# A change to a kernel

A Trainium2 kernel in raw Bass. Each change is traced through the code before it is run; then its result is given, and at the end why.

## The inputs

From the reference program:

~~~python
D_MODEL = 1024
BATCH = 1
SEQ = 512
DEPTH = 1
GRID_W = 64
CTX_LEN = 256
N_BRANCH = 4
MIX_WIDTH = D_MODEL // N_BRANCH
POOL_WINDOWS = (2, 4, 8, 16)
POOL_GROUPS = len(POOL_WINDOWS)
FNET_GROUPS = 4
HYENA_ORDER = 2
HYENA_BANDS = 16
HYENA_POS_DIM = 1 + 2 * HYENA_BANDS
HYENA_FILTER_HIDDEN = 64
HYENA_DECAY_TARGET = 1e-2
HYENA_FAST_DECAY = 0.3
HYENA_SLOW_DECAY = 1.5
HYENA_DECAY_SHIFT = 0.05
SHORT_CONV = 3
NA_HEAD_DIM = 64
NA_HEADS = MIX_WIDTH // NA_HEAD_DIM
NA_WIN_H = 8
NA_WIN_W = 16
FFN_HIDDEN = 2816
EPS = 1e-6
NEG_INF = -1e30
POOL_OFF = 0
FNET_OFF = POOL_OFF + MIX_WIDTH
HYENA_OFF = FNET_OFF + MIX_WIDTH
NA_OFF = HYENA_OFF + 3 * MIX_WIDTH
GATE_OFF = NA_OFF + 3 * MIX_WIDTH
IN_WIDTH = GATE_OFF + N_BRANCH * D_MODEL
N_MIXERS = 2
N_META = 16
FOX_HEADS = 16
FOX_HEAD_DIM = D_MODEL // FOX_HEADS
FOX_Q_BLOCK = 128
HGRN_EXPAND = 128
HGRN_HEADS = D_MODEL // HGRN_EXPAND
HGRN_DK = HGRN_EXPAND
HGRN_DV = D_MODEL // HGRN_HEADS
HGRN_CHUNK = 64
def setup_inputs(seed=0):
    out = dict(first_inputs(seed))
    for name, value in second_inputs(seed + 1).items():
        if name != "x":
            out[name + "_2"] = value
    return out
def setup_inputs(seed=0):
    import zlib
    import numpy as np
    out = dict(_drawn_inputs(seed))
    spreads = {}
    factors = {'ctx': 3.453,
     'b_mod': 4.329,
     'norm1_g': 8.0,
     'norm2_g': 7.646,
     'pool_scale': 8.0,
     'hyena_conv_b': 8.0,
     'hyena_filt_w1': 5.405,
     'hyena_filt_b1': 8.0,
     'hyena_filt_w2': 5.805,
     'hyena_filt_b2': 8.0,
     'hyena_filt_w3': 5.415,
     'hyena_filt_b3': 8.0,
     'hyena_freq': 8.0,
     'na_rpb': 8.0,
     'ffn_conv_b': 8.0,
     'attn_norm_2': 8.0,
     'ffn_norm_2': 3.906,
     'final_norm_2': 2.888,
     'fox_q_norm_2': 8.0,
     'fox_k_norm_2': 8.0}
    for name, (base, spread) in spreads.items():
        noise = np.random.default_rng([zlib.crc32(name.encode()), seed]).standard_normal(out[name].shape)
        drawn = base * np.exp(spread * noise) if base else spread * noise
        out[name] = jnp.asarray(drawn.astype(out[name].dtype))
    for name, factor in factors.items():
        out[name] = (out[name] * factor).astype(out[name].dtype)
    return out
~~~

## The kernel

This version passes the check below. Parts that the changes do not touch are left out, as marked.

~~~python
import math
import numpy as np
import concourse.bass as bass
from concourse import mybir
from concourse.alu_op_type import AluOpType as ALU
F32 = mybir.dt.float32
F32R = mybir.dt.float32r
ACT = mybir.ActivationFunctionType
AX = mybir.AxisListType
L = 512
NT = 528
ROW = 576
# ... lines 13 to 28 left out
class Tally:
# ... lines 30 to 36 left out
    def name(self, *key):
        self.value[key] = self.n
    def at(self, *key):
        return self.sem, self.value.get(key, 1) if self.counting else self.value[key]
    def last(self):
# ... lines 42 to 49 left out
class InOrder:
# ... lines 51 to 55 left out
    def act(self, o, i, f, key=(), bias=None, scale=1.0, accum=None):
        kw = {} if bias is None else {"bias": bias}
        if accum is not None:
            kw["accum_out"] = accum
        self.after_own()
        self.e.activation(o, i, f, scale=scale, **kw).then_inc(*self.done.to(*key))
    def tt(self, o, a, b, op, key=()):
        self.after_own()
        self.e.tensor_tensor(o, a, b, op).then_inc(*self.done.to(*key))
# ... lines 65 to 70 left out
    def stt(self, o, a, s, b, op0, op1, key=()):
        self.after_own()
        self.e.scalar_tensor_tensor(o, a, s, b, op0, op1).then_inc(*self.done.to(*key))
    def cp(self, o, a, key=()):
        self.after_own()
        self.e.tensor_copy(o, a).then_inc(*self.done.to(*key))
    def rcp(self, o, a, key=()):
        self.after_own()
        self.e.reciprocal(o, a).then_inc(*self.done.to(*key))
    def memset(self, o, v, key=()):
        self.after_own()
        self.e.memset(o, v).then_inc(*self.done.to(*key))
    def add_min(self, o, a, b, least, key=()):
        self.after_own()
        self.e.tensor_tensor_reduce(o, a, b, -1.0, 3.0e38, ALU.add, ALU.min, least).then_inc(*self.done.to(*key))
    def negmax(self, o, a, key=()):
        self.after_own()
        self.e.tensor_reduce(o, a, AX.X, ALU.max, negate=True).then_inc(*self.done.to(*key))
    def scan(self, o, a, b, key=()):
        self.after_own()
        self.e.tensor_tensor_scan(o, a, b, 0.0, ALU.mult, ALU.add).then_inc(*self.done.to(*key))
def build(nc, A, out):
# ... lines 93 to 96 left out
    PS = nc.alloc_psum_tensor("PS", [128, 4096], F32)
    def bank(b, n=512, p0=0, p1=128, off=0):
        return PS[p0:p1, b * 512 + off:b * 512 + off + n]
    pe, dve, acts, pool = (Tally(nc.alloc_semaphore(n)) for n in ("pe_done", "dve_done", "act_done", "pool_done"))
# ... lines 101 to 105 left out
    SM = sbt("SM", [128, 144], F32, 2880)
    CACT = sbt("CACT", [128, 16], F32, 3456)
    RST = sbt("RST", [128, 528], F32, 3520)
    FIX = 5632
    assert NV * 4 <= 960
    WS = sbt("WS", [128, 3, 2048], F32, FIX)
    WH = sbt("WH", [128, 2, 2048], F32R, FIX + 24 * U8)
    WL = sbt("WL", [128, 2, 2048], F32R, FIX + 40 * U8)
    WO = (FIX + 24 * U8, FIX + 40 * U8)
    XO = FIX + 56 * U8
    XHR = sbt("XH", [128, 8, ROW], F32R, XO)
    XLR = sbt("XL", [128, 8, ROW], F32R, XO + 32 * ROW)
    SQR = sbt("SQ", [128, 8, ROW], F32, XO + 32 * ROW)
    XH, XL, SQ = (t[:, :, ROW - NT:ROW] for t in (XHR, XLR, SQR))
    XHT, XLT, SQT = (t[:, :, ROW - L:ROW] for t in (XHR, XLR, SQR))
    ZO = XO + 64 * ROW
    HH = sbt("HH", [128, 22, L], F32R, ZO)
    HL = sbt("HL", [128, 22, L], F32R, ZO + 45056)
    X = sbt("X", [128, 8, L], F32, ZO + 90112)
    TO = ZO + 90112 + 16384
    T = [sbt(f"T{i}", [128, L], F32, TO + 2048 * i) for i in range(3)]
    assert base + TO + 6144 <= nc.sbuf_usable_end
    def zone(name, shape, dt, k):
        return sbt(name, shape, dt, ZO + int(k * U8))
# ... lines 130 to 157 left out
    HV = zone("HV", [128, 6, L], F32, 52)
# ... lines 159 to 189 left out
    NTP = [zone(f"NTP{i}", [128, 768], F32, 52 + 3 * i) for i in range(4)]
    AT = sbt("AT", [128, 4, 8], F32, 2880 + 256)
    NPT = [[zone(f"NPT0{j}", [128, 6, 2, 128], F32R, 24 + 6 * j) for j in range(2)],
# ... lines 193 to 196 left out
    MGH = zone("MGH", [128, 8, L], F32R, 16)
    MGL = zone("MGL", [128, 8, L], F32R, 32)
# ... lines 199 to 232 left out
    DECAYS = nc.dram_tensor("decays", (16, NT), F32, kind="Internal").ap()
# ... lines 234 to 236 left out
    VP = [room(f"VP{i}", [128, 5, 128], F32, 20.625 + 2.5 * i) for i in range(2)]
    SUMS = [room(f"SUMS{i}", [128, L], F32, 25.625 + 2 * i) for i in range(2)]
    E4 = zone("E4", [128, 2, 128], F32, 71.5)
# ... lines 240 to 245 stand in the diff
    SHIFTED = SM[:, 136:138]
    CA = CACT[:, :].rearrange("p (j k) -> p j k", j=2)
    MT = MODT[:, :].rearrange("p (m j) -> p m j", j=2)
    def vec(name, i=0, p0=0, p1=128):
        c = VOFF[name] + i
        return VT[p0:p1, c:c + 1]
# ... lines 252 to 257 left out
    w_in, w_mod, w_br, w_out = (rows(n) for n in ("w_in", "w_mod", "w_branch", "w_out"))
    w_up, w_dn, f_in, f_out = (rows(n) for n in ("ffn_w_up", "ffn_w_down", "fox_w_in", "fox_w_out"))
    u_in, u_out = (rows(n) for n in ("ffn_w_in", "ffn_w_out"))
    def cols(w, c, n, raw=False, k0=0, k1=8):
# ... lines 262 to 267 stand in the diff
    GATE = len(chunks)
    for dd in range(4):
        chunks += [cols(w_in, 2048 + b * 1024 + dd * 256, 256) for b in range(4)]
        chunks.append(cols(w_br, dd * 256, 256))
    OUT1 = len(chunks)
    chunks += [cols(w_out, 256 * i, 256) for i in range(4)]
    UP1 = len(chunks)
    chunks += [pairs(w_up, f) for f in range(22)]
    DN1 = len(chunks)
    chunks += [cols(w_dn, 128 * m, 128, k0=11 * h, k1=11 * h + 11) for m in range(8) for h in range(2)]
    FOXP = len(chunks)
    chunks += [cols(f_in, 256 * i, 256) for i in range(12)] + [cols(f_in, 4096, 16)]
    chunks += [cols(f_in, 256 * i, 256) for i in range(12, 16)]
# ... lines 281 to 287 stand in the diff
    RAW = 8
    ws_in = [nc.alloc_semaphore(f"ws_in{i}") for i in range(3)]
    def slot(j):
        return (j - (j > GATE)) % 3
    arrived, filled = [], [0, 0, 0]
    for j, c in enumerate(chunks):
        if j >= RAW:
# ... lines 295 to 301 stand in the diff
    def weights(j):
        nk, n = chunks[j][1:3]
        return tuple(w[:, place(j), 0:nk * n].rearrange("p (k n) -> p k n", k=nk) for w in (WH, WL))
    freed = {j: ("w", j - 2) for j in range(RAW + 2, NCH)}
    freed[PROJ] = ("w", 1)
    freed[PROJ + 1] = ("w", 3)
# ... lines 308 to 313 stand in the diff
            e.wait_ge(*dve.at("wl", GATE))
        if j in (GATE + 2, GATE + 3):
            e.wait_ge(*dve.at("na_max", 8 * (j - GATE) - 9))
        if j == UP1 + 3:
            e.wait_ge(*pe.at("shifted"))
        if j == OUT2 + 2:
            e.wait_ge(*pe.at("fx_scores", 13, 2))
        if j < RAW + 3:
# ... lines 322 to 327 stand in the diff
    def hi_chunk(a, j):
        if j >= NCH:
            return
        nk, n = chunks[j][1:3]
        a.e.wait_ge(ws_in[slot(j)], arrived[j])
        if j in freed:
            a.e.wait_ge(*pe.at(*freed[j]))
        a.act(WH[:, place(j), 0:nk * n], stage(j), ACT.Copy, key=("wh", j))
    def lo_chunk(v, j):
        if j >= NCH:
            return
        nk, n = chunks[j][1:3]
        w = WH[:, place(j), 0:nk * n].bitcast(F32)
        if j == OUT2 + 1:
            v.e.wait_ge(*pe.at("fx_scores", 15, 2))
        v.e.wait_ge(*acts.at("wh", j))
        v.tt(WL[:, place(j), 0:nk * n], stage(j), w, ALU.subtract, key=("wl", j))
    def hi_half(a, j, h):
        if h == 0:
            a.e.wait_ge(ws_in[slot(j)], arrived[j])
            a.e.wait_ge(*pe.at("gate_half", 2 * (j - GATE) - 1))
# ... lines 349 to 352 left out
    def lo_half(v, j, h):
        s = slice(1024 * h, 1024 * h + 1024)
        v.e.wait_ge(*acts.at("wh", j, h))
# ... lines 356 to 358 left out
    def mod_in_load(e, i):
        e.dma_start(MODW[i][:, :, :], w_mod[:, :, 256 * i:256 * i + 256]).then_inc(landing(f"mod_in{i}"), 16)
    LOADS = {}
    def landing(name):
        if name not in LOADS:
            LOADS[name] = nc.alloc_semaphore(f"ld_{name}")
        return LOADS[name]
    def landed(name, n=1):
        return landing(name), 16 * n
    def terms(w, wl, c, n=128, tok=(0, L), XX=(XHT, XLT), nk=8, k0=0):
        return [(w[:, k, c:c + n], wl[:, k, c:c + n], XX[0][:, k0 + k, tok[0]:tok[1]],
                 XX[1][:, k0 + k, tok[0]:tok[1]]) for k in range(nk)]
    def terms_t(w, wl, tok, XX=(XH, XL)):
        return [(XX[0][:, k, tok[0]:tok[1]], XX[1][:, k, tok[0]:tok[1]], w[:, k, :], wl[:, k, :]) for k in range(8)]
    def prod(e, o, trms, key=None, first=True, last=True):
        n = len(trms)
        for i, (lh, ll, rh, rl) in enumerate(trms):
            e.matmul(o, lh, rh, start=first and i == 0, stop=False)
            e.matmul(o, lh, rl, start=False, stop=False)
            ins = e.matmul(o, ll, rh, start=False, stop=last and i == n - 1)
        if key:
            ins.then_inc(*pe.to(*key))
# ... lines 381 to 385 left out
    def prod_by_rows(e, outs, trms, ready, key, between={}):
        for k in range(8):
            if k in between:
                between[k]()
            e.wait_ge(*ready(k))
            for o, tm in zip(outs, trms):
                lh, ll, rh, rl = tm[k]
                e.matmul(o, lh, rh, start=k == 0, stop=False)
                e.matmul(o, lh, rl, start=False, stop=False)
                ins = e.matmul(o, ll, rh, start=False, stop=k == 7)
        ins.then_inc(*pe.to(*key))
    def sums_pe(e, name, tile, n, start, stop, key, step=512):
        for i, x in enumerate(range(0, n, 128)):
            w = min(128, n - x)
            ins = e.matmul(bank(3, 1, p1=w, off=step * i), tile[:, x:x + w], ONE[:, 0:1], start=start, stop=stop)
        ins.then_inc(*pe.to(*key))
    def spread_pe(e, name, n):
        e.wait_ge(*dve.at(name, "diagonal"))
        w = min(128, n)
        e.matmul(bank(3, n), ONE[0:w, :], RST[0:w, 0:n], start=True, stop=True).then_inc(*pe.to(name, "spread"))
    def seven_pe(e, name, n):
        e.wait_ge(*dve.at(name, "sum", 6))
        sums_pe(e, name, T[2], n, True, False, (name, "sums", 6))
# ... lines 409 to 414 left out
    def square_act(a, name, k, src, n=L, tiles=T, direct=()):
        if k >= 3:
            if k - 2 in direct:
                a.e.wait_ge(*pe.at(name, "direct", k - 2))
            else:
                a.e.wait_ge(*dve.at(name, "sum", k - 2))
        a.act(tiles[2 if k == 0 else k % 2][:, 0:n], src, ACT.Square, key=(name, "square", k))
    def square_dve(v, name, k, n=L, tiles=T):
        if k == 0:
            return
        v.e.wait_ge(*acts.at(name, "square", k))
        v.tt(tiles[2][:, 0:n], tiles[2][:, 0:n], tiles[k % 2][:, 0:n], ALU.add, key=(name, "sum", k))
    def root_table_act(a):
        a.act(AT[:, 0, 7:8], ONE[:, 0:1], ACT.Sqrt)
    def root_act(a, name, n, step=512):
        w, nb = min(128, n), -(-n // 128)
        sums = PS[0:w, 1536:1536 + step * nb].rearrange("p (i c) -> p i c", c=step)[:, :, 0]
        a.e.wait_ge(*pe.at(name, "sums"))
        a.act(ST[0:w, 0:nb], sums, ACT.Sqrt, bias=SM[0:w, EPSC:EPSC + 1], scale=1.0 / D, key=(name, "root"))
    def diagonal_dve(v, name, n, before=None):
        w, nb = min(128, n), -(-n // 128)
        v.e.wait_ge(*acts.at(name, "root"))
        v.rcp(ST[0:w, 0:nb], ST[0:w, 0:nb])
        if before:
            v.e.wait_ge(*pe.at(before, "spread"))
        v.tt(RST[0:w, 0:w * nb].rearrange("p (i q) -> p i q", i=nb), ID[0:w, 0:w].unsqueeze(1).broadcast_to([w, nb, w]),
             ST[0:w, 0:nb].unsqueeze(2).broadcast_to([w, nb, w]), ALU.mult, key=(name, "diagonal"))
# ... lines 442 to 459 left out
    def xk(k):
        return X[:, k, :]
# ... lines 462 to 495 left out
    def filt3_pe(e, n):
        p, kind = divmod(n, 2)
# ... lines 498 to 506 left out
    def spectrum_pe(e, i):
        j, kind = divmod(i, 2)
# ... lines 509 to 521 left out
    def spectrum_act(a, i):
        j, kind = divmod(i, 2)
        a.e.wait_ge(*pe.at("spectrum", i, 0))
        a.act((KR, KI)[kind][:, 2 + j, :], bank(EVEN[i]), ACT.Copy, key=("spectrum", i))
    def spectrum_dve(v, i):
        j, kind = divmod(i, 2)
# ... lines 528 to 535 left out
        e.matmul(bank(0, p1=64), FW1[:, :], FT[:, :], start=True, stop=True).then_inc(*pe.to("filt1"))
# ... lines 537 to 540 left out
        e.matmul(bank(1, p1=64), FW2[:, :], FS1[0:64, :], start=True, stop=True).then_inc(*pe.to("filt2"))
# ... lines 542 to 567 left out
    def filt_dve(v, n):
        p, kind = divmod(n, 2)
# ... lines 570 to 580 left out
        sine_dve(v, bank(0, p1=64), "f_b1", 1)
        e.wait_ge(*pe.at("filt2"))
        e.wait_ge(*acts.at("sine", 1))
        sine_dve(v, bank(1, p1=64), "f_b2", 2)
# ... lines 585 to 653 left out
        for kind, op in ((0, ALU.add), (1, ALU.subtract)):
# ... lines 655 to 671 left out
        a.act(dst, src, ACT.Identity, bias=bias, scale=w1, key=key)
# ... lines 673 to 713 left out
        w, wl = weights(j)
# ... lines 715 to 827 left out
        src = HV if n == 0 else Z1
# ... lines 829 to 881 left out
        a.act(hi, full, ACT.Copy, key=key)
# ... lines 883 to 955 left out
        for hi, lo, full, what in ((Q1H, Q1L, Q1, "q_hi"), (K1H, K1L, K1, "k_hi")):
# ... lines 957 to 1047 left out
        hi, lo = NPT[g % 2]
# ... lines 1049 to 1076 left out
        w, wl = weights(j)
# ... lines 1078 to 1094 left out
        hi, lo = (z[:, 3 * x:3 * x + 3, n % 2, :] for z in NPT[(n // 2) % 2])
        return hi, lo, bank(3 + x, 384).rearrange("p (c q) -> p c q", q=128)
    def na_exp_act(a, n):
        tile, st = NTP[n % 4], AT[:, n % 4, :]
# ... lines 1099 to 1133 left out
    def na_max_dve(v, n):
        e = v.e
        h, i = n // 4, n % 4
        tile, st = NTP[n % 4], AT[:, n % 4, :]
# ... lines 1138 to 1145 left out
    def na_rcp_dve(v, n):
        st = AT[:, n % 4, :]
# ... lines 1148 to 1150 left out
    def na_dve(v):
        e = v.e
        na_rcp_dve(v, 0)
        for n in range(2, 21):
# ... lines 1155 to 1158 left out
            if 3 <= n < 19:
                for x in range(2):
                    hi, lo, src = na_parts(n - 3, x)
# ... lines 1162 to 1201 left out
    def gate_pe(e):
        drained = {n: acts.at("gate_raw", n) if n < 4 else acts.at("gate", n) for n in range(5)}
        for dd in range(4):
# ... lines 1205 to 1234 left out
            for x8 in range(8):
# ... lines 1236 to 1238 left out
                tm = [(w[:, 2 * b4 + x, 128 * m:128 * m + 128], wl[:, 2 * b4 + x, 128 * m:128 * m + 128],
# ... lines 1240 to 1311 left out
    def out1_pe(e):
        for i in range(4):
# ... lines 1314 to 1316 left out
            tm = [terms(w, wl, 128 * m, XX=(MGH, MGL)) for m in range(2)]
# ... lines 1318 to 1400 left out
    def up_pe(e, s, j0, norm, conv):
        for f in range(22):
            j = j0 + f
            w, wl = weights(j)
            e.wait_ge(*dve.at("wl", j))
            tm = [terms(w, wl, 128 * m, tok=(0, L)) for m in range(2)]
            if f == 0 and conv:
                e.wait_ge(*dve.at("out1", 5))
                raw = [terms(w, wl, 128 * m, XX=(GXH, GXL)) for m in range(2)]
                prod_by_rows(e, [up_bank(0), up_bank(1)], raw, lambda k: dve.at(norm, "raw_lo", k), (s, 1),
                             {2: lambda: eighth_pe(e, norm, L), 4: lambda: spread_pe(e, norm, L)})
            elif f == 0:
                prod_by_rows(e, [up_bank(0), up_bank(1)], tm, lambda k: dve.at(norm, "lo", k), (s, 1))
                e.wait_ge(*dve.at(norm, "sum", 7))
                sums_pe(e, norm, T[2], L, True, True, (norm, "sums"), step=1)
            elif f == 1 and conv:
                prod_by_rows(e, [up_bank(2), up_bank(3)], tm, lambda k: dve.at(norm, "lo", k), (s, 3))
            for m in range(2 if f > conv else 0):
                n = 2 * f + m
                if n >= 6 and n % 2 == 0:
                    e.wait_ge(*dve.at(s, "first", (n - 6) // 2))
                elif n >= 6:
                    e.wait_ge(*dve.at(s, "second", (n - 6) // 2))
                prod(e, up_bank(n), tm[m], (s, n))
                if n == 3 and not conv:
                    spread_pe(e, norm, L)
            pe.name("w", j)
    def up_act(a, s, j0, norm, conv):
        e = a.e
        for f in range(22):
            if f == 0 and not conv:
# ... lines 1432 to 1434 left out
                e.wait_ge(*pe.at(norm, "spread"))
                a.act(RST[:, 0:L], bank(3), ACT.Copy, key=(norm, "inverse"))
            elif f == 0:
                e.wait_ge(*pe.at(norm, "spread"))
# ... lines 1439 to 1446 left out
            if f >= 2 and conv:
                e.wait_ge(*dve.at(s, "lo", f - 2))
            if conv:
# ... lines 1450 to 1458 left out
                e.wait_ge(*dve.at(s, "first", f))
            else:
                e.wait_ge(*dve.at(s, "first", f))
# ... lines 1462 to 1466 left out
    def up_dve(v, s, j0, norm, conv):
        e = v.e
        for f in range(22):
            if f == 0 and not conv:
# ... lines 1471 to 1473 left out
                e.wait_ge(*acts.at(norm, "inverse"))
# ... lines 1475 to 1482 left out
            if conv and f == 0:
                e.wait_ge(*pe.at(s, 1))
                e.wait_ge(*acts.at(norm, "inverse"))
# ... lines 1486 to 1493 left out
            elif conv:
                e.wait_ge(*acts.at(s, "conv", f))
                conv3_dve(v, T[0][:, :], b1, vec("fconv_w", f), vec("fconv_w", 44 + f), (s, "second", f))
                e.wait_ge(*acts.at(s, "silu", f))
                v.tt(f1, f1, b0, ALU.mult, key=(s, "first", f))
            else:
                e.wait_ge(*pe.at(s, 2 * f + 1))
                v.tt(f1, b0, RST[:, 0:L], ALU.mult, key=(s, "first", f))
                v.tt(T[0][:, :], b1, RST[:, 0:L], ALU.mult)
                e.wait_ge(*acts.at(s, "silu", f))
                v.tt(f1, f1, T[0][:, :], ALU.mult, key=(s, "second", f))
            e.wait_ge(*acts.at(s, "hi", f))
            v.tt(HL[:, f, :], f1, HH[:, f, :].bitcast(F32), ALU.subtract, key=(s, "lo", f))
            if conv and f == META_AT:
# ... lines 1508 to 1513 stand in the diff
            if k >= 4:
                e.wait_ge(*dve.at(s, "x", k - 4))
            for h in range(2):
                j = j0 + 2 * k + h
                w, wl = weights(j)
                e.wait_ge(*dve.at("wl", j))
                if k == 0:
                    e.wait_ge(*dve.at(up, "lo", 11 * h + 10))
                if seven and k == 7 and h == 1:
                    seven_pe(e, seven, L)
# ... lines 1524 to 1552 stand in the diff
        for k in range(8):
            for h in range(2):
                hi_chunk(a, DN1 + 2 * k + h + 1)
            gained_act(a, "norm3", k)
            if k >= 2:
                a.e.wait_ge(*dve.at("norm3", "sum", k - 1))
            a.act((T[0] if k else T[2])[:, :], xk(k), ACT.Square, key=("normf", "square", k))
            a.act(T[1][:, :] if k else RST[:, 0:L], xk(k), ACT.Square, scale=vec("final_g", k), key=("norm3", "square", k))
# ... lines 1561 to 1585 left out
    def full_norm_dve(v, name, gain, before):
        diagonal_dve(v, name, L, before)
        v.e.wait_ge(*pe.at(name, "spread"))
        v.e.wait_ge(*acts.at(name, "gained", 6))
        v.tt(xk(0), xk(0), bank(3), ALU.mult, key=(name, "full", 0))
# ... lines 1591 to 1594 left out
        v.stt(xk(7), xk(7), vec(gain, 7), bank(3), ALU.mult, ALU.mult, key=(name, "full", 7))
    def roots_sums_pe(e):
        e.wait_ge(*dve.at("norm3", "sum", 7))
# ... lines 1598 to 1600 left out
        ins.then_inc(*pe.to("roots", "sums"))
    def roots_act(a):
        a.e.wait_ge(*pe.at("roots", "sums"))
# ... lines 1604 to 1614 left out
        for c, tile, what in ((4, T[0], "norm3"), (0, RST, "normf")):
            v.tt(tile[:, 0:L].rearrange("p (i q) -> p i q", i=4), ID[:, :].unsqueeze(1).broadcast_to([128, 4, 128]),
                 ST[:, c:c + 4].unsqueeze(2).broadcast_to([128, 4, 128]), ALU.mult, key=(what, "diagonal"))
    def roots_spread_pe(e, what):
        b, tile = (6, T[0]) if what == "norm3" else (5, RST)
        e.wait_ge(*dve.at(what, "diagonal"))
        e.matmul(bank(b), ONE[:, :], tile[:, 0:L], start=True, stop=True).then_inc(*pe.to(what, "spread"))
    def roots_turn_pe(e):
        e.wait_ge(*acts.at("inverse"))
# ... lines 1624 to 1629 left out
    def heads_pe(e, what, m, o2, first, last):
        e.wait_ge(*dve.at(what, "sq_lo", m))
# ... lines 1632 to 1636 left out
        ins.then_inc(*pe.to(what, "heads", m))
# ... lines 1638 to 1659 left out
    def foxp_pe(e):
        for i in range(4):
# ... lines 1662 to 1664 left out
            for x in range(2):
                m = 2 * i + x
                tm = terms(w, wl, 128 * x, tok=(0, L))
# ... lines 1668 to 1737 left out
        w, wl = weights(j)
# ... lines 1739 to 1743 left out
        for i in range(4):
# ... lines 1745 to 1747 left out
            for x in range(2):
# ... lines 1749 to 1753 left out
                else:
                    e.wait_ge(*acts.at("k_root"))
                    fx_rows_pe(e, 0)
                    tm = terms(w, wl, 128 * x, tok=(0, L))
# ... lines 1758 to 1786 left out
    def foxp_act(a):
# ... lines 1788 to 1816 left out
        for i in range(4):
            hi_chunk(a, FOXP + 8 + i + 1)
            for c in range(5):
# ... lines 1820 to 1822 left out
                if n == 0:
                    e.wait_ge(*pe.at("k", "heads", 7))
                    a.act(KQ[:, :], PS[0:16, 512 * 6 + HALF0:512 * 6 + HALF0 + NT], ACT.Sqrt, bias=SM[0:16, EPSC:EPSC + 1],
                          scale=1.0 / 64, key=("k_root",))
# ... lines 1827 to 1829 left out
                a.act(VF[0:rows_, c, 256 * i:256 * i + 256], bank(n % 4, 256, p1=rows_), ACT.Copy,
                      scale=SM[0:rows_, RV + c:RV + c + 1], key=("v", n))
# ... lines 1832 to 1921 left out
    QFROM = [max(0, 128 * t - 16) for t in range(5)]
    KEYS = [min(128, NT - 128 * t) for t in range(5)]
# ... lines 1924 to 2010 left out
    def fx_scores_pe(e, h):
# ... lines 2012 to 2018 left out
        for t in range(5):
            k0, k1, q0, n = 128 * t, 128 * t + KEYS[t], QFROM[t], L - QFROM[t]
# ... lines 2021 to 2107 left out
    def fx_max_dve(v, h):
# ... lines 2109 to 2114 left out
        if h >= 4:
            e.wait_ge(*landed(f"fx_shift{h % 4}", 4 * (h // 4)))
# ... lines 2117 to 2182 left out
    def out2_pe(e):
        for i in range(4):
# ... lines 2185 to 2187 left out
            tm = [terms(w, wl, 128 * m, XX=(QO, KO)) for m in range(2)]
# ... lines 2189 to 2191 left out
            else:
                for m in range(2):
# ... lines 2194 to 2196 left out
                    prod(e, out2_bank(n), tm[m], ("out2", n))
            pe.name("w", j)
    def out2_act(a):
        for i in range(4):
            if i:
                hi_chunk(a, OUT2 + i + 1)
# ... lines 2203 to 2208 stand in the diff
                lo_chunk(v, OUT2 + i + 1)
# ... lines 2210 to 2217 stand in the diff
        mix_pe(e)
        na_pe(e)
        gate_pe(e)
        out1_pe(e)
        up_pe(e, "up1", UP1, "norm2", True)
        down_pe(e, "down1", "up1", DN1)
# ... lines 2224 to 2231 stand in the diff
        front_dve(v)
        proj_dve(v)
        mix_dve(v)
        na_dve(v)
        gate_dve(v)
        out1_dve(v)
        up_dve(v, "up1", UP1, "norm2", True)
        down1_dve(v)
# ... lines 2240 to 2247 stand in the diff
        front_act(a)
        proj_act(a)
        mix_act(a)
        na_act(a)
        gate_act(a)
        out1_act(a)
        up_act(a, "up1", UP1, "norm2", True)
        down1_act(a)
# ... lines 2256 to 2263 stand in the diff
        src = A["w_mod"][512 * h:512 * h + 512, 256 * i:256 * i + 256].rearrange("(k p) n -> p k n", p=128)
        e.dma_start(MSRC[:, h, :, :], src).then_inc(landing(f"mod{h}"), 16)
    def gpsimd(e):
# ... lines 2267 to 2272 left out
        e.dma_start(CTX[:, :, :], A["ctxT"].rearrange("(k p) n -> p k n", p=128)).then_inc(landing("ctx"), 16)
        e.wait_ge(*dve.at("norm1", "lo", 7))
# ... lines 2275 to 2277 left out
        e.dma_start(CLS[:, :, :], A["four_l"].rearrange("(k p) n -> p k n", p=128)).then_inc(landing("four_l"), 16)
        e.dma_start(CC, A["four_c"].rearrange("p (k n) -> p k n", k=8)).then_inc(landing("four_c"), 16)
        e.wait_ge(*dve.at("normc", "lo", 7))
        e.wait_ge(*pe.at("norm1", "spread"))
        e.dma_start(PW[:, :, :], A["pool_wd"]).then_inc(landing("pool_wd"), 16)
        e.dma_start(CNT[:, :, :], A["inv_cnt"]).then_inc(landing("inv_cnt"), 16)
# ... lines 2284 to 2292 left out
        e.dma_start(META[:, :, :], A["metaT"].rearrange("(k p) n -> p k n", p=128)).then_inc(landing("meta"), 16)
# ... lines 2294 to 2298 left out
        e.dma_start(X[:, :, :], xsrc).then_inc(landing("x2"), 16)
        e.wait_ge(*pe.at("down1", 15))
        e.dma_start(E16[:, :, :], A["e16"]).then_inc(landing("e16"), 16)
# ... lines 2302 to 2307 stand in the diff
        load(FT[:, :], A["feats"], "feats")
        load(FW1[:, :], A["filt_w1"], "filt_w1")
        load(VT[:, :], A["vecs"], "vecs")
# ... lines 2311 to 2315 left out
        load(X[:, :, :], xsrc, "x")
# ... lines 2317 to 2338 left out
        for h in range(14):
            if h + 4 < 16:
                fx_decay_load(e, h + 4)
            if h + 4 < 16:
                fx_zero_load(e, h)
            fx_shift_load(e, h + 2)
            if h % 2 and (h + 3) // 2 < 8:
# ... lines 2346 to 2351 stand in the diff
        e.wait_ge(*landed("out", 8))
    programs = (tensor, vector, scalar, gpsimd, sync)
    for program in programs:
        program(Dry())
# ... lines 2356 to 2363 left out
def constants():
# ... lines 2365 to 2390 left out
    tt = np.arange(L)
    inv = np.zeros((128, 2, L))
    for g, win in enumerate((2, 4, 8, 16)):
        lo = np.clip(tt - win // 2, 0, L)
# ... lines 2395 to 2414 left out
def pack(x):
    A = {}
# ... lines 2417 to 2483 left out
~~~

## The check

Each version is built for the chip and then run in the instruction-level simulator with its race detector on. The run must end, and the outputs must be finite and agree with the reference within bounds. A version can fail by a data race, a semaphore race, a deadlock, NaN or inf, wrong values, a read of memory that it has not written, or a refusal by the build. The simulator fills memory that was never written with NaN and refuses most reads of bytes that still belong to an earlier tile.

## Change 1, to the kernel above

~~~diff
--- before.py
+++ after.py
@@ -240,6 +240,18 @@
     TF = room("TF", [128, L], F32, 29.625)
     QO = zone("QO", [128, 8, L], F32R, 0)
     KO = zone("KO", [128, 8, L], F32R, 16)
+    TSH, TSL = (zone(n, [128, 3, 4, 256], F32R, k) for n, k in (("TSH", 32), ("TSL", 76)))
+    TS = zone("TS", [128, 4, 4, 256], F32, 60)
+    SA = zone("SA", [128, 4, 512], F32, 52)
+    SB = zone("SB", [128, 4, 512], F32, 88)
+    UG = zone("UG", [128, 2, 512], F32, 96)
+    PC = zone("PC", [128, 4, 256], F32, 100)
+    XPARK = nc.dram_tensor("xpark", (128, 8 * L), F32, kind="Internal").ap()
+    HPARK = [nc.dram_tensor(f"hpark{i}", (128, 6 * L), F32, kind="Internal").ap() for i in range(2)]
+    def home(f):
+        return f if f < 16 else f - 11
+    def kept(f):
+        return f + 11 if 5 <= f < 11 else home(f)
     A1, AC, A2, QG, FINV, G12, RV = 0, 8, 16, 32, 40, 48, 56
     EPSC = 143
     ST = SM[:, 128:140]
@@ -262,6 +274,8 @@
         return raw, k1 - k0, n, [(0, w[:, k0:k1, c:c + n])]
     def pairs(w, f):
         return False, 8, 256, [(128 * x, w[:, :, 2816 * x + 128 * f:2816 * x + 128 * f + 128]) for x in range(2)]
+    def blocks(w, f):
+        return False, 8, 256, [(x, w[:, :, 2816 * (1 - x) + 128 * f:2816 * (1 - x) + 128 * f + 128]) for x in range(2)]
     chunks = [cols(w_mod, 256 * i, 256, raw=True) for i in range(8)]
     PROJ = len(chunks)
     chunks += [cols(w_in, 256 * i, 256) for i in range(8)]
@@ -281,7 +295,7 @@
     OUT2 = len(chunks)
     chunks += [cols(f_out, 256 * i, 256) for i in range(4)]
     UP2 = len(chunks)
-    chunks += [pairs(u_in, f) for f in range(22)]
+    chunks += [blocks(u_in, f) for f in range(22)]
     DN2 = len(chunks)
     chunks += [cols(u_out, 128 * m, 128, k0=11 * h, k1=11 * h + 11) for m in range(8) for h in range(2)]
     NCH = len(chunks)
@@ -295,7 +309,7 @@
             filled[slot(j)] += 16 * len(c[3])
         arrived.append(filled[slot(j)])
     def place(j):
-        return (j - RAW + (j > GATE) + (j > GATE + 1)) % 2
+        return (j - RAW + (j > GATE) + (j > GATE + 1) + (j >= DN2)) % 2
     def stage(j):
         nk, n = chunks[j][1:3]
         return WS[:, slot(j), 0:nk * n]
@@ -308,6 +322,7 @@
     freed[GATE + 1] = ("w", GATE)
     freed[GATE + 2] = ("w", GATE + 1)
     freed[GATE + 3] = ("na_values", 7)
+    freed[DN2] = ("up2", 21, 5)
     def load_chunk(e, j):
         raw, nk, n, parts = chunks[j]
         if j == GATE + 1:
@@ -322,6 +337,11 @@
             e.wait_ge(*pe.at("w", j - 4))
         else:
             e.wait_ge(*dve.at("wl", j - 3))
+        if UP2 <= j < DN2:
+            view = stage(j).rearrange("p (x k n) -> p x k n", x=2, k=nk)
+            for x, src in parts:
+                e.dma_start(view[:, x, :, :], src).then_inc(ws_in[slot(j)], 16)
+            return
         view = stage(j).rearrange("p (k n) -> p k n", k=nk)
         for c, src in parts:
             e.dma_start(view[:, :, c:c + src.shape[2]], src).then_inc(ws_in[slot(j)], 16)
@@ -1508,6 +1528,308 @@
                 meta_scale_dve(v)
             if conv and f == META_AT + 1:
                 meta_rest_dve(v)
+    UNIT_OF = {1: (0, 0), 6: (1, 0), 5: (1, 1), 7: (2, 0), 3: (2, 1), 4: (3, 1), 2: (3, 0)}
+    def unit(w, f, b):
+        p1 = place(UP2 + 1)
+        if b == 0:
+            return w[:, p1, 0:512] if f % 2 else w[:, p1, 1536:2048]
+        return (w[:, p1, 512:1536], w[:, 1 - p1, 0:1024], w[:, 1 - p1, 1024:2048])[b - 1]
+    def sums_of(f):
+        return SA if f == 1 else SB
+    def unit_source(f, b):
+        st = stage(UP2 + f)
+        if b == 0:
+            return st[:, 0:512]
+        if b == 3:
+            return st.rearrange("p (x n) -> p x n", x=2)[:, :, 512:1024]
+        return sums_of(f)[:, 2 * b - 2:2 * b, :].rearrange("p x n -> p (x n)")
+    def unit_cells(w, f, b):
+        u = unit(w, f, b)
+        return u.rearrange("p (x n) -> p x n", x=2) if b == 3 else u
+    def hi_unit(a, f, b):
+        if b in (0, 3):
+            a.e.wait_ge(ws_in[slot(UP2 + f)], arrived[UP2 + f])
+        else:
+            a.e.wait_ge(*pool.at("up2_s", f, b))
+        if f == 1:
+            a.e.wait_ge(*pe.at("w", UP2 - 1 if b < 2 else UP2))
+        elif b == 0 and f > 2:
+            a.e.wait_ge(*pe.at("up2", f - 2, 1))
+        elif b:
+            a.e.wait_ge(*pe.at("up2", f - 1, (5, 3, 2)[b - 1]))
+        a.act(unit_cells(WH, f, b), unit_source(f, b), ACT.Copy, key=("up2_wh", f, b))
+    def lo_unit(v, f, b):
+        v.e.wait_ge(*acts.at("up2_wh", f, b))
+        v.tt(unit_cells(WL, f, b), unit_source(f, b), unit_cells(WH, f, b).bitcast(F32), ALU.subtract,
+             key=("up2_wl", f, b))
+        if b == 3:
+            dve.name("wl", UP2 + f)
+    def sums_pool(g, f, b):
+        st = stage(UP2 + f).rearrange("p (a n) -> p a n", a=4)
+        S = sums_of(f)
+        if b == 1:
+            g.e.wait_ge(ws_in[slot(UP2 + f)], arrived[UP2 + f])
+        if f == 2 and b == 1:
+            g.e.wait_ge(*landed("x_out"))
+        if f > 1:
+            g.e.wait_ge(*dve.at("up2_wl", f - 1, b))
+        if b == 1:
+            g.tt(S[:, 1, :], st[:, 2, :], st[:, 3, :], ALU.add)
+            g.tt(S[:, 0, :], S[:, 1, :], st[:, 0, :], ALU.subtract, key=("up2_s", f, 1))
+        else:
+            g.tt(S[:, 2, :], st[:, 2, :], st[:, 0, :], ALU.subtract)
+            g.tt(S[:, 3, :], st[:, 1, :], S[:, 0, :], ALU.subtract, key=("up2_s", f, 2))
+    def rows_of(p):
+        if p in (6, 5, 7):
+            x = (6, 5, 7).index(p)
+            return TSH[:, x, :, :], TSL[:, x, :, :]
+        k0, c = {1: (0, 0), 2: (4, 0), 3: (4, 256), 4: (0, 256)}[p]
+        return XHT[:, k0:k0 + 4, c:c + 256], XLT[:, k0:k0 + 4, c:c + 256]
+    PLACE_OF = {1: (0, 0), 6: (0, 256), 5: (1, 0), 7: (1, 256), 3: (2, 0), 4: (2, 256), 2: (0, 0)}
+    def part_bank(f, p, n=256):
+        b, off = PLACE_OF[p]
+        return bank(((0, 1, 2), (6, 4, 5))[f % 2][b], n, off=off)
+    def part_pe(e, f, p):
+        b, x = UNIT_OF[p]
+        wh, wl = (unit(w, f, b)[:, 512 * x:512 * x + 512] for w in (WH, WL))
+        rh, rl = rows_of(p)
+        tm = [(wh[:, 128 * k:128 * k + 128], wl[:, 128 * k:128 * k + 128], rh[:, k, :], rl[:, k, :]) for k in range(4)]
+        prod(e, part_bank(f, p), tm, ("up2", f, p))
+    def up2_pe(e):
+        w, wl = (t[:, place(UP2), :].rearrange("p (x k n) -> p x k n", x=2, k=8) for t in (WH, WL))
+        e.wait_ge(*dve.at("wl", UP2))
+        tm = [terms(w[:, m], wl[:, m], 0) for m in range(2)]
+        prod_by_rows(e, [bank(1), bank(2)], tm, lambda k: dve.at("norm4", "lo", k), ("up2", 0))
+        e.wait_ge(*dve.at("norm4", "sum", 7))
+        pe.name("w", UP2)
+        sums_pe(e, "norm4", T[2], L, True, True, ("norm4", "sums"), step=1)
+        for f in range(1, 22):
+            e.wait_ge(*dve.at("up2_wl", f, 0))
+            if f > 2:
+                e.wait_ge(*dve.at("up2_c11", f - 2))
+            part_pe(e, f, 1)
+            e.wait_ge(*dve.at("up2_wl", f, 1))
+            if f == 1:
+                e.wait_ge(*dve.at("t_lo", 3))
+            part_pe(e, f, 6)
+            if f == 2:
+                e.wait_ge(*dve.at("up2_times", 0))
+            part_pe(e, f, 5)
+            e.wait_ge(*dve.at("up2_wl", f, 2))
+            part_pe(e, f, 7)
+            if f == 1:
+                spread_pe(e, "norm4", L)
+            part_pe(e, f, 3)
+            e.wait_ge(*dve.at("up2_wl", f, 3))
+            if f == 1:
+                e.wait_ge(*dve.at("t_fourth"))
+            part_pe(e, f, 4)
+            e.wait_ge(*acts.at("up2_copy", f, 1))
+            part_pe(e, f, 2)
+            pe.name("w", UP2 + f)
+    def up2_copy(a, f, p):
+        a.e.wait_ge(*pe.at("up2", f, p))
+        if p == 1:
+            if f > 2:
+                a.e.wait_ge(*dve.at("up2_c11", f - 2))
+            a.act(first_copy(f), part_bank(f, 1), ACT.Copy, key=("up2_copy", f, p))
+            return
+        if f > 1:
+            a.e.wait_ge(*pool.at("up2_c22", f - 1))
+        else:
+            a.e.wait_ge(*landed("x_out"))
+        a.act(PC[:, 1, :], part_bank(f, 5), ACT.Copy, key=("up2_copy", f, p))
+    def first_copy(f):
+        return T[0][:, 256 * (f % 2):256 * (f % 2) + 256]
+    def up2_tile(f):
+        return T[1 + f % 2][:, :]
+    def up2_silu_act(a, f):
+        a.e.wait_ge(*dve.at("up2_first", f))
+        a.act(up2_tile(f), up2_tile(f), ACT.Silu, key=("up2_silu", f))
+    def up2_hi_act(a, f):
+        a.e.wait_ge(*dve.at("up2_times", f))
+        if f == 16:
+            a.e.wait_ge(*landed("h_out", 2))
+        a.act(HH[:, home(f), :], up2_tile(f), ACT.Copy, key=("up2_hi", f))
+    def up2_act(a):
+        hi_unit(a, 1, 0)
+        hi_unit(a, 1, 1)
+        root_act(a, "norm4", L, step=1)
+        hi_unit(a, 1, 2)
+        a.e.wait_ge(*pe.at("w", UP2))
+        a.e.wait_ge(*dve.at("t_fourth_full"))
+        a.act(XHT[:, 0:4, 256:512], TS[:, 3, :, :], ACT.Copy, key=("t_fourth_hi",))
+        for f in range(1, 22):
+            if f > 1:
+                hi_unit(a, f, 3)
+            up2_copy(a, f, 1)
+            if f > 1:
+                up2_silu_act(a, f - 1)
+            else:
+                hi_unit(a, 1, 3)
+            if f < 21:
+                hi_unit(a, f + 1, 0)
+                hi_unit(a, f + 1, 1)
+            else:
+                hi_chunk(a, DN2)
+            up2_copy(a, f, 5)
+            if f == 1:
+                a.e.wait_ge(*pe.at("norm4", "spread"))
+                a.act(RST[:, 0:L], bank(3), ACT.Copy, key=("norm4", "inverse"))
+                up2_silu_act(a, 0)
+            up2_hi_act(a, f - 1)
+            if f < 21:
+                hi_unit(a, f + 1, 2)
+        up2_silu_act(a, 21)
+        up2_hi_act(a, 21)
+    def up2_combined_dve(v, f):
+        e = v.e
+        e.wait_ge(*pe.at("up2", f, 4))
+        e.wait_ge(*pool.at("up2_t", f))
+        v.tt(UG[:, :, :].rearrange("p x n -> p (x n)")[:, 256:768], part_bank(f, 3, 512),
+             PC[:, 2:4, :].rearrange("p x n -> p (x n)"), ALU.add, key=("up2_cc", f))
+        e.wait_ge(*pool.at("up2_c22", f))
+        v.tt(up2_tile(f), UG[:, 1, :], RST[:, 0:L], ALU.mult, key=("up2_first", f))
+        e.wait_ge(*pe.at("up2", f, 2))
+        v.tt(UG[:, 0, 0:256], part_bank(f, 2), first_copy(f), ALU.add, key=("up2_c11", f))
+    def up2_second_dve(v, f):
+        v.e.wait_ge(*pe.at("up2", f, 6))
+        v.e.wait_ge(*acts.at("up2_copy", f, 1))
+        if f == 1:
+            v.e.wait_ge(*landed("x_out"))
+        v.tt(PC[:, 0, :], part_bank(f, 6), first_copy(f), ALU.add, key=("up2_u2", f))
+    def up2_third_dve(v, f):
+        v.e.wait_ge(*pe.at("up2", f, 7))
+        v.tt(PC[:, 3, :], part_bank(f, 7), PC[:, 0, :], ALU.add, key=("up2_u3", f))
+    def up2_times_dve(v, f):
+        v.e.wait_ge(*acts.at("up2_silu", f))
+        v.tt(up2_tile(f), up2_tile(f), bank(1) if f == 0 else UG[:, 0, :], ALU.mult, key=("up2_times", f))
+    def up2_lo_dve(v, f):
+        v.e.wait_ge(*acts.at("up2_hi", f))
+        v.tt(HL[:, home(f), :], up2_tile(f), HH[:, home(f), :].bitcast(F32), ALU.subtract, key=("up2", "lo", f))
+    def up2_dve(v):
+        e = v.e
+        lo_unit(v, 1, 0)
+        lo_unit(v, 1, 1)
+        diagonal_dve(v, "norm4", L)
+        lo_unit(v, 1, 2)
+        e.wait_ge(*acts.at("t_fourth_hi"))
+        v.tt(XLT[:, 0:4, 256:512], TS[:, 3, :, :], XHT[:, 0:4, 256:512].bitcast(F32), ALU.subtract, key=("t_fourth",))
+        for f in range(1, 22):
+            if f > 1:
+                up2_combined_dve(v, f - 1)
+            lo_unit(v, f, 3)
+            up2_second_dve(v, f)
+            if f > 1:
+                up2_times_dve(v, f - 1)
+            if f < 21:
+                lo_unit(v, f + 1, 0)
+                lo_unit(v, f + 1, 1)
+            else:
+                lo_chunk(v, DN2)
+            up2_third_dve(v, f)
+            if f == 1:
+                e.wait_ge(*acts.at("norm4", "inverse"))
+                v.tt(up2_tile(0), bank(2), RST[:, 0:L], ALU.mult, key=("up2_first", 0))
+                up2_times_dve(v, 0)
+            up2_lo_dve(v, f - 1)
+            if f < 21:
+                lo_unit(v, f + 1, 2)
+        up2_combined_dve(v, 21)
+        up2_times_dve(v, 21)
+        up2_lo_dve(v, 21)
+    def up2_pool(g):
+        e = g.e
+        e.wait_ge(*dve.at("t", 3))
+        sums_pool(g, 1, 1)
+        sums_pool(g, 1, 2)
+        sums_pool(g, 2, 1)
+        sums_pool(g, 2, 2)
+        for f in range(1, 22):
+            e.wait_ge(*acts.at("up2_copy", f, 5))
+            e.wait_ge(*dve.at("up2_u2", f))
+            if f > 1:
+                e.wait_ge(*dve.at("up2_first", f - 1))
+            g.tt(PC[:, 2, :], PC[:, 0, :], PC[:, 1, :], ALU.add, key=("up2_t", f))
+            e.wait_ge(*dve.at("up2_u3", f))
+            g.tt(UG[:, 1, 256:512], PC[:, 3, :], PC[:, 1, :], ALU.add, key=("up2_c22", f))
+            if f + 2 < 22:
+                sums_pool(g, f + 2, 1)
+                sums_pool(g, f + 2, 2)
+    def t_first_dve(v, n):
+        v.tt(TS[:, 1, n, :], SQT[:, n, 256:512], SQT[:, n, 0:256], ALU.subtract)
+    def t_third_dve(v, i):
+        v.stt(TS[:, 2, i, :], X[:, i, 256:512], vec("ffn_g", i), SQT[:, i + 4, 256:512], ALU.mult, ALU.subtract)
+    def t_rest_dve(v, i):
+        v.stt(TS[:, 0, i, :], X[:, i, 0:256], vec("ffn_g", i), TS[:, 2, i, :], ALU.mult, ALU.subtract, key=("t", i))
+        v.stt(TS[:, 3, i, :], X[:, i + 4, 0:256], vec("ffn_g", i + 4), TS[:, 0, i, :], ALU.mult, ALU.subtract)
+    def t_hi_act(a, i):
+        a.e.wait_ge(*dve.at("t", i))
+        a.act(TSH[:, :, i, :], TS[:, 0:3, i, :], ACT.Copy, key=("t_hi", i))
+    def t_lo_dve(v, i):
+        v.e.wait_ge(*acts.at("t_hi", i))
+        v.tt(TSL[:, :, i, :], TS[:, 0:3, i, :], TSH[:, :, i, :].bitcast(F32), ALU.subtract, key=("t_lo", i))
+    def down2_pe(e):
+        for k in range(8):
+            if k >= 4:
+                e.wait_ge(*dve.at("down2", "x", k - 4))
+            for h in range(2):
+                j = DN2 + 2 * k + h
+                w, wl = weights(j)
+                e.wait_ge(*dve.at("wl", j))
+                if k == 7 and h == 1:
+                    seven_pe(e, "norm5", L)
+                tm = [(w[:, i, :], wl[:, i, :], HH[:, kept(11 * h + i), :], HL[:, kept(11 * h + i), :]) for i in range(11)]
+                if k == 0 and h == 0:
+                    e.wait_ge(*dve.at("up2", "lo", 4))
+                    prod(e, bank(7), tm[0:5], last=False)
+                    for i in range(3):
+                        e.wait_ge(*landed(f"h_in{i}", 2))
+                        prod(e, bank(7), tm[5 + 2 * i:7 + 2 * i], ("down2", 0) if i == 2 else None, first=False, last=False)
+                else:
+                    if k == 0:
+                        e.wait_ge(*dve.at("up2", "lo", 21))
+                    prod(e, bank(DRING[k % 4]), tm, ("down2", 2 * k + h), first=h == 0, last=h == 1)
+                pe.name("w", j)
+    def down2_act(a):
+        for k in range(8):
+            for h in range(2):
+                hi_chunk(a, DN2 + 2 * k + h + 1)
+            if k == 7:
+                root_table_act(a)
+            a.e.wait_ge(*dve.at("down2", "x", k))
+            square_act(a, "norm5", k, xk(k))
+            if k < 7:
+                a.act(xk(k), xk(k), ACT.Copy, scale=vec("final2_g", k), key=("norm5", "gained", k))
+    def down2_dve(v):
+        for k in range(8):
+            for h in range(2):
+                lo_chunk(v, DN2 + 2 * k + h + 1)
+            v.e.wait_ge(*pe.at("down2", 2 * k + 1))
+            v.tt(SQT[:, k % 2, :], bank(DRING[k % 4]), RST[:, 0:L], ALU.mult)
+            if k == 0:
+                v.e.wait_ge(*landed("x_in"))
+            v.tt(xk(k), xk(k), SQT[:, k % 2, :], ALU.add, key=("down2", "x", k))
+            if k < 7:
+                square_dve(v, "norm5", k)
+    def park_load(e, what):
+        if what == "x_out":
+            e.wait_ge(*dve.at("norm4", "sum", 7))
+            e.wait_ge(*dve.at("t_fourth_full"))
+            e.dma_start(XPARK.rearrange("p (k n) -> p k n", k=8), X[:, :, :]).then_inc(landing("x_out"), 16)
+        elif what == "h_out":
+            e.wait_ge(*dve.at("up2", "lo", 10))
+            for x, t in enumerate((HH, HL)):
+                e.dma_start(HPARK[x].rearrange("p (k n) -> p k n", k=6), t[:, 5:11, :].bitcast(F32)).then_inc(landing("h_out"), 16)
+        elif what == "h_in":
+            for i, p in enumerate((6, 5, 7)):
+                e.wait_ge(*pe.at("up2", 21, p))
+                for x, t in enumerate((HH, HL)):
+                    e.dma_start(t[:, 16 + 2 * i:18 + 2 * i, :].bitcast(F32), HPARK[x].rearrange("p (k n) -> p k n", k=6)[:, 2 * i:2 * i + 2, :]).then_inc(
+                        landing(f"h_in{i}"), 16)
+        else:
+            e.wait_ge(*dve.at("up2_times", 21))
+            e.dma_start(X[:, :, :], XPARK.rearrange("p (k n) -> p k n", k=8)).then_inc(landing("x_in"), 16)
     DRING = (7, 0, 1, 2)
     def down_pe(e, s, up, j0, seven=None):
         for k in range(8):
@@ -1524,29 +1846,13 @@
                 prod(e, bank(DRING[k % 4]), terms(w, wl, 0, XX=(HH, HL), nk=11, k0=11 * h), (s, 2 * k + h),
                      first=h == 0, last=h == 1)
                 pe.name("w", j)
-    def down_act(a, s, j0, norm):
-        for k in range(8):
-            for h in range(2):
-                hi_chunk(a, j0 + 2 * k + h + 1)
-            if k == 7:
-                root_table_act(a)
-            a.e.wait_ge(*dve.at(s, "x", k))
-            square_act(a, norm, k, xk(k))
-            if k < 7:
-                a.act(xk(k), xk(k), ACT.Copy, scale=vec("final2_g", k), key=(norm, "gained", k))
-    def down_dve(v, s, j0, norm):
-        for k in range(8):
-            for h in range(2):
-                lo_chunk(v, j0 + 2 * k + h + 1)
-            v.e.wait_ge(*pe.at(s, 2 * k + 1))
-            v.tt(xk(k), xk(k), bank(DRING[k % 4]), ALU.add, key=(s, "x", k))
-            if k < 7:
-                square_dve(v, norm, k)
     def gained_act(a, name, k):
         a.e.wait_ge(*dve.at(name, "gained", k))
         a.act(XHT[:, k, 0:L], SQT[:, k, 0:L], ACT.Copy, key=(name, "hi", k))
-    def gained_dve(v, name, k, gain):
+    def gained_dve(v, name, k, gain, between=None):
         v.ts(SQT[:, k, 0:L], xk(k), gain, None, ALU.mult, key=(name, "gained", k))
+        if between:
+            between(v, k % 4)
         v.e.wait_ge(*acts.at(name, "hi", k))
         v.tt(XLT[:, k, 0:L], SQT[:, k, 0:L], XHT[:, k, 0:L].bitcast(F32), ALU.subtract, key=(name, "lo", k))
     def down1_act(a):
@@ -2203,6 +2509,8 @@
             for n in (2 * i, 2 * i + 1):
                 gained_act(a, "norm4", n)
                 square_act(a, "norm4", n, xk(n))
+                if n >= 4:
+                    t_hi_act(a, n - 4)
     def out2_dve(v):
         for i in range(4):
             if i:
@@ -2210,8 +2518,14 @@
             for n in (2 * i, 2 * i + 1):
                 v.e.wait_ge(*pe.at("out2", max(n, 1)))
                 v.tt(xk(n), xk(n), out2_bank(n), ALU.add, key=("out2", n))
-                gained_dve(v, "norm4", n, vec("ffn_g", n))
+                gained_dve(v, "norm4", n, vec("ffn_g", n), t_first_dve if n < 4 else t_third_dve)
                 square_dve(v, "norm4", n)
+                if n >= 4:
+                    t_rest_dve(v, n - 4)
+                if n >= 5:
+                    t_lo_dve(v, n - 5)
+        dve.name("t_fourth_full")
+        t_lo_dve(v, 3)
     def tensor(e):
         front_pe(e)
         proj_pe(e)
@@ -2224,8 +2538,8 @@
         foxp_pe(e)
         fox_pe(e)
         out2_pe(e)
-        up_pe(e, "up2", UP2, "norm4", False)
-        down_pe(e, "down2", "up2", DN2, "norm5")
+        up2_pe(e)
+        down2_pe(e)
         mean_pe(e, "norm5", L)
     def vector(e):
         v = InOrder(e, dve)
@@ -2240,8 +2554,8 @@
         foxp_dve(v)
         fox_dve(v)
         out2_dve(v)
-        up_dve(v, "up2", UP2, "norm4", False)
-        down_dve(v, "down2", DN2, "norm5")
+        up2_dve(v)
+        down2_dve(v)
         full_norm_dve(v, "norm5", "final2_g", "norm4")
     def scalar(e):
         a = InOrder(e, acts)
@@ -2256,8 +2570,8 @@
         foxp_act(a)
         fox_act(a)
         out2_act(a)
-        up_act(a, "up2", UP2, "norm4", False)
-        down_act(a, "down2", DN2, "norm5")
+        up2_act(a)
+        down2_act(a)
         root_act(a, "norm5", L)
     xsrc = A["xT"].rearrange("(k p) n -> p k n", p=128)
     def mod_load(e, i, h):
@@ -2302,6 +2616,7 @@
         e.dma_start(E2[:, :, :], A["e2"]).then_inc(landing("e2"), 16)
         e.dma_start(E4[:, :, :], A["e4"]).then_inc(landing("e4"), 16)
         fox_pool(g)
+        up2_pool(g)
     def sync(e):
         def load(dst, src, name):
             e.dma_start(dst, src).then_inc(landing(name), 16)
@@ -2346,6 +2661,13 @@
                 fx_pair_load(e, (h + 3) // 2)
         for j in range(OUT2 + 1, NCH):
             load_chunk(e, j)
+            if j == UP2 + 2:
+                park_load(e, "x_out")
+            if j == UP2 + 14:
+                park_load(e, "h_out")
+            if j == DN2 + 2:
+                park_load(e, "h_in")
+                park_load(e, "x_in")
         for k in range(8):
             e.wait_ge(*dve.at("norm5", "full", k))
             e.dma_start(out[128 * k:128 * k + 128, :], X[:, k, :]).then_inc(landing("out"), 16)
~~~

### Trace

1. Hunks in order.
- New zones, in KiB from ZO: TSH 32–44, TSL 76–88, TS 60–76, SA 52–60, SB 88–96, UG 96–100, PC 100–104. New DRAM `XPARK`, `HPARK`; index maps `home`, `kept`.
- `blocks` replaces `pairs` for UP2: swapped halves, k-contiguous.
- `place` gains `(j >= DN2)`; `freed[DN2]`; `load_chunk` has a blocked branch.
- A large block adds a seven-product scheme: weight units, pool sums, banks 0/1/2 and 6/4/5, UG/PC combines, down2, parking.
- `down_act` and `down_dve` go; `gained_dve` gains `between`.
- out2 adds TS/TSH/TSL work. Engine programs call the new functions, and sync parks X and H.

2. Is the algebra right? Stage quarters are A11, A12, A21, A22. The pool makes S[1]=A21+A22, S[0]=S[1]-A11, S[2]=A21-A11, S[3]=A12-S[0]. TS[1]=B12-B11, TS[2]=B12-B22, TS[0]=B11-TS[2], TS[3]=B21-TS[0]. P7 has both factors negated, so its sign is kept. P4 is negated, so C21=U3+P4' is right. `PC[:, 2:4]` holds U4|U3 and `part_bank(f, 3, 512)` holds P3|P4', giving C12|C21. C22=U3+P5 and C11=P1+P2. All four agree.

3. Which half gets Silu? Block x=1 is columns 128f, formerly b0, and `UG[:, 1, :]` or bank(2) feeds `up2_first`. The value half is multiplied without RST; `down2_dve` multiplies by `RST[:, 0:L]`, which is per token and commutes with the down product. RST is next rewritten by the norm5 diagonal, later on DVE.

4. XL and SQ share memory. Is SQT read too late? `between(v, k % 4)` runs after the gain and before the XLT write, so rows n and i+4 are intact. TS[3] goes into XHT rows 0–3, columns 256–511, only after `pe.at("w", UP2)`; P4 reads it after `t_fourth`.

5. Weight places: let p1=place(UP2+1). Unit 0 alternates 0:512 and 1536:2048 of p1; unit 1 is 512:1536; units 2 and 3 fill the other place. f=1 waits w(UP2-1) for b<2 and w(UP2) for b=2,3. f=2, b=0 has no wait of its own, but its columns belonged to UP2-1, already covered. f=3, b=0 waits P1(1). Units 1, 2, 3 wait P5, P3, P2 of f-1, each the last product of its unit. place(DN2) differs from place(UP2+1) by 22 in the sum, so it is p1. Its 1408 columns are free after P1, P6, P5 of f=21, which is `("up2", 21, 5)`. DN2+1 takes the other place after w(UP2+21).

6. Stage reuse: load f+3 waits `wl`(f), named after unit 3's low part. The low parts of units 1 and 2 waited for ACT, and ACT for the pool sums, so every stage reader is covered. Two DMAs give 32, matching `len(c[3])`.

7. Scratch reuse. SB(f) waits the f-1 low parts. PC[1](f) waits c22(f-1). Pool writes PC[2](f) and UG[1] only after first(f-1). DVE reaches PC[0](f) after waiting c22(f-1). first_copy(f) waits c11(f-2). up2_tile(f) is reused after lo(f-2), which waited hi(f-2). T[2] at f=1 follows PE's P4(1), which is after the norm4 sums.

8. Can the four streams lock? f=1: ACT makes units 0 and 1, the root, unit 2, TS[3]; PE makes P1, P6, P5, P7, the spread, P3. ACT makes unit 3 after the P1 copy, then PE makes P4, P2. Pool's s(2,1) needs `x_out`, which needs `t_fourth_full`, already reached. A middle trip, f=10: unit 3 waits P2(9), whose copy is earlier on ACT; silu(9) waits combined(9), which needs P4(9); unit 1 of 11 waits P5(10) and pool sums made in trip 9. Last: `hi_chunk(DN2)` waits P5(21), which needs only earlier units. No cycle appears.

9. Parking. `x_out` waits sum 7 and `t_fourth_full`. Pool writes SB, ACT writes PC[1] and DVE writes PC[0] after `landed("x_out")`. `h_out` takes slots 5–10 after lo 10; hi(16) waits both transfers before writing slot 5. `h_in` puts 5–10 in slots 16–21: each 4 KiB piece is one TSH/TSL block, released after P6, P5, P7 of f=21 in that order. `kept` reads 16–21 for 5–10 and 5–10 for 16–21. `x_in` waits times 21, after the last UG/PC use; `down2_dve` waits `x_in`.

10. HL overlaps: slots 4–7 cover SA, dead after unit 2 of f=1. Slots 8–15 cover TS, dead after `t_fourth`. QO/KO lie under HH slots 0–15; out2 finished on PE before norm4's last rows.

11. PSUM reuse: P1(f) waits c11(f-2), which follows every f-2 reader. At f=2 bank 1 was read by times 0, and P5 waits for it; bank 2 was read earlier on DVE. Down2's bank 0 comes after lo 21, past c11(20).

12. Within one f, P1 (columns 0–255) and P6 (256–511) share a bank. PE waits `up2_wl`(f,1) before P6, and at f=1 also `t_lo` 3, but not the copy, while `up2_copy(a, f, 1)` reads P1. P5's ACT read beside P7's write, and the P6 read beside P2, look the same. No bytes overlap: P2 waits the P1 copy before overwriting it. Each `start` clears bits of finished groups only, so values hold. The Trainium skill states, on its PSUM page, that two engines in one bank and quadrant collide on silicon even at disjoint columns. By bytes there is no race; by bank there is one in every trip.

13. Legality: pool operands are all SBUF; DVE takes one PSUM input per instruction (`part_bank` with PC or T, bank(1) with T). All start at partition 0. Each product writes 256 columns in one bank. But for `E4`, the fox buffers under TS, TSH and TSL, and their last non-PE readers, are in left-out lines; no verdict rests on them.

14. Weighing: algebra, units, parking and slots all close. The riskiest new access is the ACT read of P1 while PE writes P6 in the same bank. Its bytes are closed by `e.wait_ge(*acts.at("up2_copy", f, 1))` before P2; bank-level sharing is the remaining risk and would appear as B. The forecast is a pass, with that reservation.

Verdict before the run: it passes the check (chance of passing: 64 in 100).

### Result

The version failed with a data race.

~~~text
PsumBankConflict: PSUM bank conflict (core 0): Activation READ(PS) and the earlier PE WRITE(PS) both use PSUM bank 6, partitions 0-31, and nothing orders them: the earlier instruction is PE instruction #6035 and engine Activation is only synchronized with PE instructions through #6023.
Prior Instruction I-7050 :  PE Matmult out=[dt.float32@PS_set+3328:[[4096, 128], [1, 256]]] in=[dt.float32r@TSH_213_set+768:[[3072, 128], [1, 256]], dt.float32r@WL_59_set+896:[[4096, 128], [1, 128]]] start_tensor_calc=False stop_tensor_calc=True tile_size=(128, 128) tile_position=(0, 0)  update:S[pe_done]++1
Current Instruction I-15349 : ACT Activation wait:S[act_done]>=679 out=[dt.float32@T0_66_set+256:[[512, 128], [1, 256]]] in=[dt.float32@PS_set+3072:[[4096, 128], [1, 256]], 0, 1, 0] func=ActivationFunctionType.Copy  update:S[act_done]++1
~~~

## Trying a fix

Step 12 found it: ACT's P1 read at 3072 shares bank 6 with P6's last matmul, #6035 at 3328, while #6023 ends P1. P6 needs the P1 copy, P7 the P5 copy, and P2 `up2_u2`; other banks would need a new layout.

~~~diff
--- before.py
+++ after.py
@@ -1612,4 +1612,5 @@
             if f == 1:
                 e.wait_ge(*dve.at("t_lo", 3))
+            e.wait_ge(*acts.at("up2_copy", f, 1))
             part_pe(e, f, 6)
             if f == 2:
@@ -1617,4 +1618,5 @@
             part_pe(e, f, 5)
             e.wait_ge(*dve.at("up2_wl", f, 2))
+            e.wait_ge(*acts.at("up2_copy", f, 5))
             part_pe(e, f, 7)
             if f == 1:
@@ -1625,5 +1627,5 @@
                 e.wait_ge(*dve.at("t_fourth"))
             part_pe(e, f, 4)
-            e.wait_ge(*acts.at("up2_copy", f, 1))
+            e.wait_ge(*dve.at("up2_u2", f))
             part_pe(e, f, 2)
             pe.name("w", UP2 + f)
~~~

Each read of a shared bank now precedes the next write there, and the P5 copy also precedes DVE's P7 read through PE. The new risk is a cycle. The P5 copy follows unit 1 of f+1, whose pool sums come in the previous pool trip; u2 follows unit 3's low part, which P4 already awaits. In trip 1 `x_out` needs only out2 work. No cycle appears, though a hidden fault later in the chain remains possible. Chance of passing: 80 in 100.

The patched version passed the check.

The pass confirms that the three waits satisfy the check with banks, zones and the seven products unchanged; the patched version was not run on a chip. The patch cures the fault with real ordering. It gives up PE running P6 and P7 beside the ACT copies, and P2 beside the DVE read of P6. P7 now also stands behind ACT's units 0 and 1 of f+1, or behind `hi_chunk(a, DN2)` at f=21. No wait was tested alone.

## Why change 1 failed

The deciding rule is order per PSUM bank and 32-partition quadrant between any two engines, reads against reads included, whatever the columns. The message shows it for a read and a write at disjoint columns; the Trainium skill's PSUM page states the whole rule. Before the change, `up_pe` wrote product n to `up_bank(n)`, whose definition is in left-out lines, and, from the seventh product on, waited for DVE's `first` or `second` before writing again.

A chip can be harmed when the accesses overlap: that page reports `PSUM_COLLISION` and wrong read data, even at disjoint columns.

The trace in hindsight. Step 12 reached the exact pair and wrote "By bytes there is no race; by bank there is one in every trip", after citing the bank rule. Step 14 closed only the bytes with `e.wait_ge(*acts.at("up2_copy", f, 1))`, kept the bank sharing as a remaining risk, and still forecast a pass. The unchecked assumption was that disjoint bytes satisfy the check.

Three more pairs of that kind were in the failing code. Step 12 mentioned two and left them open: ACT's P5 read beside P7's write, and DVE's P6 read beside P2's write. In the patched version P7 waits for the P5 copy and P2 for `up2_u2`. Step 12 did not name the third: ACT's P5 read beside DVE's P7 read, since `up2_third_dve` waits only for `pe.at("up2", f, 7)`. That same wait now orders it through PE, because P7 itself follows the P5 copy. Step 11 followed reuse only from one `f` to later ones, so its waits say nothing about the sharing inside one `f`.

To carry over. When a change packs two products into one PSUM bank, check that any two engines' accesses to that bank in a shared 32-partition quadrant are ordered, reads and writes alike. Disjoint columns close nothing, and an unordered pair found by bank and quadrant is the finding.
